# A change to a kernel

A Trainium2 kernel in raw Bass. Each change is traced through the code before it is run; then its result is given, and at the end why.

## The inputs

From the reference program:

~~~python
D_MODEL = 1024
BATCH = 1
SEQ = 256
DEPTH = 2
CTX_LEN = 256
GRID_W = 64
N_MOD = 9
D_FF = 2816
FFN_RES = 0.5
POOL_WIDTH = 256
POOL_WINDOWS = (2, 4, 8, 16)
POOL_GROUP = POOL_WIDTH // 4
DN_HEADS = 4
DN_DK = 64
DN_DV = 64
DN_CONV = 5
DN_CHUNK = 64
DN_QK = DN_HEADS * DN_DK
DN_VW = DN_HEADS * DN_DV
DN_CONV_CH = 2 * DN_QK + DN_VW
ATT_HEADS = 8
ATT_KV = 2
ATT_GROUP = ATT_HEADS // ATT_KV
ATT_HD = 64
ATT_BLOCK = 128
ROPE_BASE = 10000.0
N_BRANCH = 3
MIX_WIDTH = POOL_WIDTH + DN_VW + ATT_HEADS * ATT_HD
IN_SPLITS = (POOL_WIDTH, DN_CONV_CH, DN_VW, 4 * DN_HEADS,
             ATT_HEADS * ATT_HD, ATT_KV * ATT_HD, ATT_KV * ATT_HD, N_BRANCH * D_MODEL)
IN_COLS = POOL_WIDTH + DN_CONV_CH + DN_VW + 4 * DN_HEADS + ATT_HEADS * ATT_HD + 2 * ATT_KV * ATT_HD + N_BRANCH * D_MODEL
kernel_name = "hybrid_pool_deltanet_gqa_prefix_dit"
F32 = jnp.float32
_drawn_inputs = setup_inputs
def setup_inputs(seed: int = 0) -> dict:
    key = jax.random.key(seed)
    ks = iter(jax.random.split(key, 40))
    D = D_MODEL
    nrm = lambda shape, scale: jax.random.normal(next(ks), shape, F32) * scale
    gain = lambda shape: 1.0 + nrm(shape, 0.02)
    a_log = jnp.log(jax.random.uniform(next(ks), (DEPTH, 2, DN_HEADS), F32, 1.0, 16.0))
    dt = jnp.exp(jax.random.uniform(next(ks), (DEPTH, 2, DN_HEADS), F32, np.log(1e-3), np.log(1e-1)))
    dt_bias = dt + jnp.log(-jnp.expm1(-dt))
    w_branch = jnp.concatenate([nrm((DEPTH, POOL_WIDTH, D), POOL_WIDTH ** -0.5),
                                nrm((DEPTH, DN_VW, D), DN_VW ** -0.5),
                                nrm((DEPTH, ATT_HEADS * ATT_HD, D), (ATT_HEADS * ATT_HD) ** -0.5)], axis=1)
    return {
        "x": nrm((BATCH, SEQ, D), 1.0),
        "c": nrm((BATCH, D), 1.0),
        "ctx": nrm((BATCH, CTX_LEN, D), 1.0),
        "c_ctx": nrm((D,), 1.0),
        "w_ada": nrm((DEPTH, D, N_MOD * D), 0.5 * D ** -0.5),
        "b_ada": nrm((DEPTH, N_MOD * D), 0.02),
        "norm_ffn1": gain((DEPTH, D)),
        "w_ffn1_in": nrm((DEPTH, D, 2 * D_FF), D ** -0.5),
        "w_ffn1_out": nrm((DEPTH, D_FF, D), D_FF ** -0.5),
        "norm_mix": gain((DEPTH, D)),
        "w_in": nrm((DEPTH, D, IN_COLS), D ** -0.5),
        "pool_w": nrm((DEPTH, 4, POOL_GROUP, POOL_GROUP), POOL_GROUP ** -0.5),
        "pool_scale": gain((DEPTH, POOL_WIDTH)),
        "dn_conv": nrm((DEPTH, DN_CONV, DN_CONV_CH), DN_CONV ** -0.5),
        "dn_a_log": a_log,
        "dn_dt_bias": dt_bias,
        "dn_norm": gain((DEPTH, DN_DV)),
        "q_norm": gain((DEPTH, ATT_HD)),
        "k_norm": gain((DEPTH, ATT_HD)),
        "w_branch": w_branch,
        "w_out": nrm((DEPTH, D, D), D ** -0.5),
        "norm_ffn2": gain((DEPTH, D)),
        "w_ffn2_in": nrm((DEPTH, D, 2 * D_FF), D ** -0.5),
        "w_ffn2_out": nrm((DEPTH, D_FF, D), D_FF ** -0.5),
        "norm_final": gain((D,)),
    }
def setup_inputs(seed=0):
    import zlib
    import numpy as np
    out = dict(_drawn_inputs(seed))
    spreads = {}
    factors = {'norm_ffn1': 8.0,
     'norm_mix': 8.0,
     'pool_scale': 8.0,
     'dn_norm': 8.0,
     'q_norm': 8.0,
     'k_norm': 8.0,
     'norm_ffn2': 8.0,
     'norm_final': 2.794}
    for name, (base, spread) in spreads.items():
        noise = np.random.default_rng([zlib.crc32(name.encode()), seed]).standard_normal(out[name].shape)
        drawn = base * np.exp(spread * noise) if base else spread * noise
        out[name] = __import__('jax').numpy.asarray(drawn.astype(out[name].dtype))
    for name, factor in factors.items():
        out[name] = (out[name] * factor).astype(out[name].dtype)
    return out
~~~

## The kernel

This version passes the check below. Parts that the changes do not touch are left out, as marked.

~~~python
from contextlib import ExitStack
import numpy as np
import concourse.bass as bass
from concourse import mybir
F32 = mybir.dt.float32
F32R = mybir.dt.float32r
ACT = mybir.ActivationFunctionType
ALU = mybir.AluOpType
AXX = mybir.AxisListType.X
P = 128
D = 1024
KD = D // P
LAT, CTX = 256, 256
TOK = LAT + CTX
TT = TOK // P
DEPTH = 2
FF = 2816
KF = FF // P
GRID_W = 64
WINDOWS = (2, 4, 8, 16)
HEADS = 4
HD = 64
QH = 8
TAPS = 5
EPS = 1e-6
N_MOD = 9
ADA = N_MOD * KD
OFF_POOL, OFF_QKV, OFF_Z, OFF_BA, OFF_AQ, OFF_AK, OFF_AV, OFF_GATE = 0, 256, 1024, 1280, 1296, 1808, 1936, 2064
CHUNKS = ((0, 6), (6, 12), (12, 17), (17, 22))
N_FFN = 2 * KF + 4 * KD
N_PROJ = 16
N_MIX = N_PROJ + 4 * KD + KD
FFN_BASE = (0, N_FFN + N_MIX, 2 * N_FFN + N_MIX, 3 * N_FFN + 2 * N_MIX)
MIX_BASE = (N_FFN, 3 * N_FFN + N_MIX)
FFN_STAGE = (0, 2, 3, 5)
# ... lines 36 to 41 stand in the diff
ADA_FIRST = 2 * KD
ADA_REST = DEPTH * ADA - ADA_FIRST
ADA_ROUNDS = (KF + KD - 2, KF + 1, KF // 2 + 2)
ADA_BASE = (0, KF + KD - 2, 2 * KF + KD - 1)
assert 2 * sum(ADA_ROUNDS) == ADA_REST
V_ADA, V_N1, V_NM, V_N2, V_PS, V_CONV, V_DN, V_QN, V_KN = 0, 72, 80, 88, 96, 98, 128, 129, 130
N_VEC = 131
LEVELS = (16, 32, 64)
SUB = LEVELS[0]
QUAD = 2 * SUB
PREP_UNITS = ((6, 6), (5, 6))
SPREAD, PACKED = 5, 2
NAT = (4 * QH, 2 * QH)
N_GATE = 3 * KD
GATE_BLOCK, BRANCH_BLOCK = N_PROJ, N_PROJ + N_GATE
SUM_POINTS, NORM_POINTS, LAST_POINTS = 3, 9, 2
LAST_UNITS = (4, 6)
Y_ORDER = (0, 1, 4, 5, 6, 7, 2, 3)
Y_EARLY = 6
POOL_POINTS = (4, 2)
QKV_TILES = (2, 3, 4, 5, 0, 1)
PREP_POINTS = 4
SCAN_UNITS = ((1, 2, 0, 2, 0, 2, 0), (2, 3, 2, 3, 0, 3, 0))
SCAN_POINTS = len(SCAN_UNITS[0])
DELTA_POINTS = PREP_POINTS + 1 + SCAN_POINTS
NORM_ORDER = (4, 5, 6, 7, 8, 0, 1, 2, 3)
def gate_plan(l):
    units = [KD] * SUM_POINTS + [2] * NORM_POINTS + [2] * POOL_POINTS[l] + [(1, 2)[l]] * NAT[l]
    rest = N_GATE * KD - sum(units) - sum(LAST_UNITS) - 2 * sum(SCAN_UNITS[l])
    for w in range(2):
        n = rest * (w + 1) // 2 - rest * w // 2
        units += [PREP_UNITS[l][w]] * PREP_POINTS + [n - PREP_UNITS[l][w] * PREP_POINTS] + list(SCAN_UNITS[l])
    units += LAST_UNITS
    return [sum(units[:i]) for i in range(len(units) + 1)]
def gates_finished(l, p):
    if p < 0 or p + 1 >= len(gate_plan(l)):
        return range(0)
    return range(gate_plan(l)[p] // KD, gate_plan(l)[p + 1] // KD)
def pool_point(l, i):
    return SUM_POINTS + NORM_POINTS + i
def head_point(l, n):
    return pool_point(l, POOL_POINTS[l]) + n
def delta_point(l, w, i):
    return head_point(l, NAT[l]) + w * DELTA_POINTS + i
C_ID, C_SWAP, C_HEADS = 0, 128, 256
N_KEEP = 384
C_TRI, C_LV = N_KEEP, N_KEEP + 256
C_COS = C_LV + len(LEVELS) * 2 * 64
C_SIN = C_COS + LAT
C_MIN = C_SIN + LAT
C_LOW = C_MIN + 2 * P
C_HALF = C_LOW + SUB * SUB
N_CONST = N_KEEP + 2 * D
C_IDR = C_HALF + 8
assert C_IDR + P <= N_CONST
NEVER = -2.0 ** 100
def build_program(nc, a):
    with ExitStack() as ctx:
        def sb(name, shape, dt=F32, at=ctx):
            return at.enter_context(nc.sbuf_tensor(name, shape, dt))
        def sem(name):
            return ctx.enter_context(nc.semaphore(name))
        class Signal:
            def __init__(self, name, *per_layer):
                self.sem = sem(name)
                self.before = [sum(per_layer[:i]) for i in range(len(per_layer))]
            def at(self, layer, n):
                return self.before[layer] + n
        ones = sb("ones", [P, P])
        eps_col = sb("eps_col", [P, 1])
        one_col = sb("one_col", [P, 1])
        vecs = sb("vecs", [P, DEPTH, N_VEC])
        nfin = sb("nfin", [P, KD])
        c_in = sb("c_in", [P, KD, 2])
        c_act = sb("c_act", [P, KD, 2])
        ada_sum = sb("ada_sum", [P, 4])
        scale_first = sb("scale_first", [P, KD, 2])
        sb("pad_rows", [P, 8])
# ... lines 120 to 127 stand in the diff
        w_hi = sb("w_hi", [P, RING, KD * P], F32R)
        ada = sb("ada", [P, 2, KD * P])
        buf_a = sb("buf_a", [P, 2, TOK])
        buf_b = sb("buf_b", [P, 2, TOK])
        rms = sb("rms", [P, TOK])
        inv = sb("inv", [P, TOK])
        consts = sb("consts", [P, N_KEEP])
        with ExitStack() as s:
            c_wide = sb("c_wide", [P, 2, D], at=s)
        with ExitStack() as s:
            masks_r = sb("masks_r", [P, N_CONST - N_KEEP], F32R, at=s)
        ident_r = masks_r[:, C_IDR - N_KEEP:C_IDR - N_KEEP + P]
        masks = sb("masks", [P, N_CONST - N_KEEP])
        gate_sums = nc.dram_tensor("gate_sums", (DEPTH, N_GATE, P, TOK), F32, kind="Internal")
        mod_rest = sb("mod_rest", [P, ADA_REST // 2, 4])
        mod = sb("mod", [P, DEPTH, ADA, 2])
        gain = sb("gain", [P, DEPTH, 3, KD, 2])
        ident = consts[:, C_ID:C_ID + P]
        swap = consts[:, C_SWAP:C_SWAP + P]
        head_ones = consts[:, C_HEADS:C_HEADS + P]
        cos = masks[:, C_COS - N_KEEP:C_COS - N_KEEP + LAT]
        sin = masks[:, C_SIN - N_KEEP:C_SIN - N_KEEP + LAT]
        def tri(d):
            return masks[:, d * P:(d + 1) * P]
        low_mask = masks[:, C_LOW - N_KEEP:C_HALF - N_KEEP]
        def side_rows(z):
            return masks[:, C_HALF - N_KEEP + 2 + z:C_HALF - N_KEEP + 3 + z]
        def minus_rows(h, r):
            return masks[r, C_HALF - N_KEEP + 4 + h:C_HALF - N_KEEP + 5 + h]
        def half_rows(h, r):
            return masks[r, C_HALF - N_KEEP + 2 + h:C_HALF - N_KEEP + 3 + h]
        def mask_never(d):
            return masks_r[:, C_MIN - N_KEEP + d * P:C_MIN - N_KEEP + (d + 1) * P].rearrange(
                "p (o n) -> p o n", o=1).to_broadcast([P, 4, P])
        def mask_level(i):
            return masks[:, C_LV - N_KEEP + i * P:C_LV - N_KEEP + (i + 1) * P].rearrange(
                "p (z o n) -> p z o n", z=2, o=1).to_broadcast([P, 2, 4, 64])
        with ExitStack() as s:
            ada_first = sb("ada_first", [P, ADA_FIRST, KD * P], at=s)
# ... lines 167 to 174 stand in the diff
        qkvT = sb("qkvT", [P, 6, TOK], at=mixer)
        s = ExitStack()
        pre = sb("pre", [P, 2, 2, LAT + 4], at=s)
        conv = sb("conv", [P, 2, TOK], at=s)
        kT = sb("kT", [P, TOK], at=s)
        v_nat = sb("v_nat", [P, TT, P], at=s)
        pool_nat = sb("pool_nat", [P, TT, 2 * P], at=s)
        pool_mats = sb("pool_mats", [P, 2, 4, LAT], at=s)
        pooled = sb("pooled", [P, 2, 2, LAT], at=s)
        prob = sb("prob", [P, 2, TOK], at=s)
        probT = sb("probT", [P, 2, TOK], at=s)
        w_pool = sb("w_pool", [P, 2, HD], at=s)
        ba_rowsT = sb("ba_rowsT", [P, TOK], at=s)
        sb("pad_ba", [P, 2416], at=s)
        ba_raw = sb("ba_raw", [P, KD * P], at=s)
        ba_hi = sb("ba_hi", [P, KD * P], F32R, at=s)
        ba_lo = sb("ba_lo", [P, KD * P], F32R, at=s)
        s.close()
        s = ExitStack()
        k_nat = sb("k_nat", [P, TT, 2 * P], at=s)
        amT = sb("amT", [P, 16, P], at=s)
        tm = sb("tm", [P, 16, P], at=s)
        qkm = sb("qkm", [P, 16, P], at=s)
        q_dec = sb("q_dec", [P, 2, TOK], at=s)
        em = sb("em", [P, 2, 4, P], at=s)
        eg = sb("eg", [P, 2, 4, P], at=s)
        wT = sb("wT", [P, 2, TT, P], at=s)
        state = sb("state", [P, 2, 2, HD], at=s)
        vnew = sb("vnew", [P, 2, 2, HD], at=s)
        ba = sb("ba", [P, TT, 16], at=s)
        ba_rows = sb("ba_rows", [P, 16], at=s)
        beta = sb("beta", [P, TT, 8], at=s)
        beta_minus = sb("beta_minus", [P, TT, 8], at=s)
        gdt = sb("gdt", [P, TT, 8], at=s)
        g_abs = sb("g_abs", [P, TT, 8], at=s)
        g_log = sb("g_log", [P, TT, 8], at=s)
        neg_a = sb("neg_a", [P, 8], at=s)
        g_cum = sb("g_cum", [P, 2, TT, 4], at=s)
        g_exp = sb("g_exp", [P, 2, TT, 4], at=s)
        g_end = sb("g_end", [P, 2, TT, 4], at=s)
        g_state = sb("g_state", [P, 2, 2, TT], at=s)
        stat = sb("stat", [P, 2, 4], at=s)
        g_minus = sb("g_minus", [P, 2, TT, 4], at=s)
        sb("pad", [P, 104], at=s)
        um = sb("um", [P, 16, P], at=s)
        xm = sb("xm", [P, 16, HD], at=s)
        vd_nat = sb("vd_nat", [P, TT, 2 * P], at=s)
        y = sb("y", [P, KD, TOK], at=s)
        s.close()
        oT = qkvT[:, 4:6, :]
        ke = xm
        sub = xm[:, :, :].rearrange("p q n -> p (q n)")
        sub_pack, sub_sum, sub_t, sub_raw = sub[:, 0:512], sub[:, 0:256], sub[:, 256:512], sub[:, 512:1024]
        sub_part, sub_back = sub_raw, sub_raw
        quads = [slice(q * QUAD, (q + 1) * QUAD) for q in range(P // QUAD)]
        def packed(h, q):
            r = quads[q]
            out = []
            for e in range(2):
                c = q * QUAD + e * SUB
                to = sub_pack[r, :].rearrange("p (i z t e) -> p e z t i", z=2, t=8, e=2)[:, e, :, 4 * h:4 * h + 4, :]
                old = amT[r, 4 * h:4 * h + 4, c:c + SUB].rearrange("p (o t) n -> p o t n", o=1)
                out.append((to, old.to_broadcast([QUAD, 2, 4, SUB]), minus_rows(e, r)))
            return out
        def sub_halves(r0, rows, c0, cols, row_step=SUB, col_step=1):
            return bass.AP(xm, 2 * P + r0 * SUB + c0, [[8 * P, P], [(SUB + 1) * SUB // 2, 2], [row_step, rows], [col_step, cols]])
        def sub_terms(at, left):
            if left:
                return bass.AP(xm, at, [[8 * P, P], [SUB, SUB // 2], [0, SUB // 2], [1, SUB // 2]])
            return bass.AP(xm, at, [[8 * P, P], [0, SUB // 2], [1, SUB // 2], [SUB, SUB // 2]])
        def turned_back(q, h):
            r = quads[q]
            c = q * QUAD + h * SUB
            return (tm[r, :, c:c + SUB], sub_back[r, :].rearrange("p (x t h) -> p t x h", t=16, h=2)[:, :, :, h],
                    half_rows(h, r))
        def t_mat(d, q):
            return tm[:, 8 * (1 - d) + q, :]
        def t_old(b, q, n):
            return bass.AP(tm, q * P + b, [[16 * P, P], [8 * P - b, 2], [2 * b, n * 64 // b], [1, b]])
        def t_bank(d, h):
# ... lines 255 to 266 left out
        ps = ctx.enter_context(nc.psum_tensor("ps", [P, 8, 512], F32))
# ... lines 268 to 272 left out
        s_raw = [sem(f"raw_loaded{i}") for i in range(RING)]
# ... lines 274 to 434 left out
        def proj_bank(n):
            return n if n < RING else n % 2
# ... lines 437 to 459 left out
        def _(sp):
# ... lines 461 to 470 left out
            def load(j, b, src, cols=KD * P, wait=True):
                if wait:
                    sp.wait_ge(s_pe, b - RING + 1)
                sp.dma_start(raw[:, j, 0:cols], src).then_inc(s_raw[j], 16)
            def ffn(f):
# ... lines 476 to 481 left out
                with sp.Fori(1 if f == 0 else 0, KF // 2) as it:
                    up(it)
                with sp.Fori(0, KD) as i:
                    for j, (k0, k1) in enumerate(CHUNKS):
                        load(j, b0 + 2 * KF + 4 * i + j, a["w_down"][f, i, :, k0 * P:k1 * P], (k1 - k0) * P)
            def mix(l):
# ... lines 488 to 499 left out
                for n in range(RING):
# ... lines 501 to 508 left out
                for n in range(RING, N_PROJ):
                    load(n % RING, b0 + n, a["w_proj"][l, n])
                for g in range(N_GATE + 4):
                    src = a["w_gate"][l, g] if g < N_GATE else a["w_merge"][l, g - N_GATE]
                    load(g % RING, b0 + GATE_BLOCK + g, src)
# ... lines 514 to 518 left out
                for m in range(4, 2 * KD):
                    src = a["w_merge"][l, m] if m < KD else a["w_out"][l, m - KD]
                    load(m % RING, b0 + BRANCH_BLOCK + m, src)
# ... lines 522 to 534 left out
        def _(pool):
# ... lines 536 to 632 left out
            with pool.Fori(1, KF) as r:
                load_ada(r)
            for k in range(KD):
                if k < KD - 2:
                    load_ada(KF + k)
# ... lines 638 to 652 left out
        def _(act):
# ... lines 654 to 669 left out
            def cast(j, cols=KD * P):
                return act.activation(w_hi[:, j % RING, 0:cols], raw[:, j, 0:cols], ACT.Copy)
            def landed(j, base, it=0):
                act.wait_ge(s_raw[j], 16 * (base // RING + 1) + 16 * it)
            def norm(s, l, which, n):
# ... lines 675 to 698 left out
                for k in range(KD):
# ... lines 700 to 707 left out
                    act.activation(h_hi[:, k, 0:n], buf_b[:, k % 2, 0:n], ACT.Copy).then_inc(s_hhi, 1)
                    if k == KD - 3 and s in FFN_STAGE:
                        casts(2, 4)
            def split_norm(s, l, which):
# ... lines 712 to 732 left out
                def upper(p, k):
                    c = part_cols(s, p, TOK)
                    act.wait_ge(s_act, shifted[k])
                    act.activation(h_hi[:, k, c], norm_slot(k)[:, c], ACT.Copy).then_inc(s_hhi, 1)
# ... lines 737 to 759 left out
            def ffn(f):
                n = n_tok(f)
                b0, p0 = FFN_BASE[f], f * KF
                def finish(q, j):
# ... lines 764 to 766 left out
                    def upper():
                        act.wait_ge(s_mul, p0 + q + 1)
                        act.activation(a_hi[:, q, 0:n], buf_b[:, j, 0:n], ACT.Copy).then_inc(s_ahi, 1)
                    return silu, upper
                def pair(q, j, it=0):
                    silu, upper = finish(q - 1, 1 - j)
                    silu()
                    for m in range(2):
                        landed(2 * (1 - j) + m, b0 + RING, it)
# ... lines 776 to 778 left out
                def down(i, j):
                    k0, k1 = CHUNKS[j]
                    landed(j, b0 + 2 * KF, i)
# ... lines 782 to 784 left out
                with act.Fori(0, KF // 2 - 1) as it:
                    pair(2 * it + 1, 1, it)
                    pair(2 * it + 2, 0, it)
                silu, upper = finish(KF - 2, 0)
# ... lines 789 to 792 left out
                silu, upper = finish(KF - 1, 1)
# ... lines 794 to 797 left out
                with act.Fori(1, KD) as i:
                    for j in range(RING):
                        down(i, j)
            def mixer_act(l):
# ... lines 802 to 831 left out
                def block(n):
                    landed(n % RING, b0 + n - n % RING)
                    cast(n % RING).then_inc(s_hi, 1)
# ... lines 835 to 862 left out
                def y_upper(j):
                    k = Y_ORDER[j]
                    act.activation(a_hi[:, KD + k, 0:no], y[:, k, 0:no], ACT.Copy).then_inc(yhi.sem, 1)
                for n in range(N_PROJ + 3):
                    if n >= RING:
# ... lines 868 to 1038 left out
                for i in range(KD):
# ... lines 1040 to 1043 left out
                    act.activation(a_hi[:, i, 0:no], buf_b[:, 0, 0:no], ACT.Copy).then_inc(mhi.sem, 1)
# ... lines 1045 to 1060 left out
        def _(vec):
# ... lines 1062 to 1098 left out
            def norm(s, n, final=False):
# ... lines 1100 to 1122 left out
                for k in range(KD):
# ... lines 1124 to 1126 left out
                    vec.tensor_tensor(h_lo[:, k, 0:n], buf_b[:, k % 2, 0:n], h_hi[:, k, 0:n].bitcast(F32),
# ... lines 1128 to 1130 left out
            def split_norm(s):
# ... lines 1132 to 1164 left out
                def rest(p, k):
                    c = part_cols(s, p, TOK)
                    vec.wait_ge(s_hhi, KD * part(s, p) + k + 1)
                    vec.tensor_tensor(h_lo[:, k, c], norm_slot(k)[:, c], h_hi[:, k, c].bitcast(F32),
# ... lines 1169 to 1202 left out
            def lower(j, b, cols=KD * P):
                vec.wait_ge(s_hi, b + 1)
                vec.tensor_tensor(w_lo[:, j % RING, 0:cols], raw[:, j, 0:cols],
                                  w_hi[:, j % RING, 0:cols].bitcast(F32), ALU.subtract).then_inc(s_lo, 1)
# ... lines 1207 to 1212 left out
            def ffn(f):
                n, l, which = n_tok(f), f // 2, 2 * (f % 2)
                b0, p0 = FFN_BASE[f], f * KF
# ... lines 1216 to 1220 left out
                def hidden_lower(q, j):
                    vec.wait_ge(s_ahi, p0 + q + 1)
                    vec.tensor_tensor(a_lo[:, q, 0:n], buf_b[:, j, 0:n], a_hi[:, q, 0:n].bitcast(F32),
# ... lines 1224 to 1246 left out
                bd = b0 + 2 * KF
# ... lines 1248 to 1253 left out
                with vec.Fori(0, KF // 2 - 1) as it:
# ... lines 1255 to 1257 left out
                multiply(KF - 2, 0)
                if f < 3:
                    r = r0 + (KF - 2 if f < 2 else KF // 2 - 1)
                    modulate(r, 0)
                    modulate(r, 1)
                hidden_lower(KF - 2, 0)
                down(0, 1)
                multiply(KF - 1, 1)
                hidden_lower(KF - 1, 1)
                if f == 0:
                    modulations(0, 2, 3)
                if f < 2:
                    modulate(r0 + KF - 1, 0)
                    modulate(r0 + KF - 1, 1)
                down(0, 2)
                down(0, 3)
                if f == 0:
                    modulate(KF, 0)
                    modulate(KF, 1)
# ... lines 1277 to 1288 left out
                turn(0, 1, KF + 1 if f == 0 else ADA_BASE[1] + KF if f == 1 else ADA_BASE[2] + KF // 2 if f == 2 else None)
                with vec.Fori(1, KD // 2 - 1) as it:
                    turn(it, 0, KF + 2 * it if f == 0 else None)
                    turn(it, 1, KF + 2 * it + 1 if f == 0 else None)
                turn(KD // 2 - 1, 0, ADA_BASE[2] + KF // 2 + 1 if f == 2 else None)
# ... lines 1294 to 1299 left out
            def mixer_vec(l):
# ... lines 1301 to 1322 left out
                def gates(p):
                    for g in gates_finished(l, p - 1):
                        lower((g + 3) % RING, b0 + GATE_BLOCK + g + 3)
                for n in range(N_PROJ + 3):
                    if n >= RING:
                        lower(n % RING, b0 + n)
# ... lines 1329 to 1508 left out
                def y_lower(j):
                    k = Y_ORDER[j]
                    vec.wait_ge(yhi.sem, yhi.at(l, j + 1))
                    vec.tensor_tensor(a_lo[:, KD + k, 0:no], y[:, k, 0:no], a_hi[:, KD + k, 0:no].bitcast(F32),
                                      ALU.subtract).then_inc(ylo.sem, 1)
                for w in range(2):
# ... lines 1515 to 1528 left out
                    for i, b in enumerate(LEVELS):
# ... lines 1530 to 1539 left out
                        for n in late[i:i + 1]:
                            lower(n % RING, b0 + n)
# ... lines 1542 to 1607 left out
                for i in range(KD):
# ... lines 1609 to 1614 left out
                    lower((i + 3) % RING, bm + i + 3)
                    vec.wait_ge(mhi.sem, mhi.at(l, i + 1))
                    vec.tensor_tensor(a_lo[:, i, 0:no], buf_b[:, 0, 0:no], a_hi[:, i, 0:no].bitcast(F32),
                                      ALU.subtract).then_inc(mlo.sem, 1)
                bo = bm + KD
                for i in range(KD if l else SPLIT_OUT):
                    vec.wait_ge(s_pe, bo + i + 1)
                    add_to_x(i, 7 * i if i < 2 else 4 + i % 2, no, l, 1).then_inc(outd.sem, 1)
                    if i + 3 < KD:
                        lower((i + 3) % RING, bo + i + 3)
# ... lines 1625 to 1652 left out
        def _(pe):
# ... lines 1654 to 1717 left out
            def products(out, rows_hi, rows_lo, j, k, i, n, first, last):
                wh, wl = w_hi[:, j % RING, k * P:(k + 1) * P], w_lo[:, j % RING, k * P:(k + 1) * P]
                c = n if isinstance(n, slice) else slice(0, n)
                pe.matmul(out, wh, rows_hi[:, i, c], start=first, stop=False)
                pe.matmul(out, wh, rows_lo[:, i, c], start=False, stop=False)
                return pe.matmul(out, wl, rows_hi[:, i, c], start=False, stop=last)
            def dense(j, b, bank, n, hi=h_hi, lo=h_lo, at=0):
# ... lines 1725 to 1728 left out
            def first_four(s, b):
                lag = 3
                for p in range(2):
                    c = part_cols(s, p, TOK)
                    def product(m, k):
                        return products(ps[:, m, c], h_hi, h_lo, m, k, k, c, k == 0, k == KD - 1)
# ... lines 1735 to 1751 left out
                    for m in range(2, RING):
# ... lines 1753 to 1758 left out
                            ins.then_inc(s_pe, 1)
            def first_two(s, b, n):
                pe.wait_ge(s_lo, b + 2)
                for k in range(KD):
                    pe.wait_ge(s_h, KD * part(s) + k + 1)
                    for m in range(2):
                        ins = products(ps[:, m, 0:n], h_hi, h_lo, m, k, k, n, k == 0, k == KD - 1)
                        if k == KD - 1:
                            ins.then_inc(s_pe, 1)
            def ffn(f):
                n, s = n_tok(f), FFN_STAGE[f]
                b0, p0 = FFN_BASE[f], f * KF
                def up(q, j):
                    for m in range(2):
                        dense(2 * j + m, b0 + 2 * q + m, 2 * j + m, n).then_inc(s_pe, 1)
                if NORM_PARTS[s] == 2:
                    first_four(s, b0)
                else:
                    first_two(s, b0, n)
                    up(1, 1)
                with pe.Fori(1, KF // 2) as it:
                    for j in range(2):
                        pe.wait_ge(s_mul, p0 + 2 * it + j - 1)
                        up(2 * it + j, j)
                def down(it, j):
                    i = 2 * it + j
                    if not (f == 0 and isinstance(it, int)):
                        pe.wait_ge(s_down, KD * f + i - 1)
                    for m, (k0, k1) in enumerate(CHUNKS):
                        if isinstance(it, int) and i == 0:
                            pe.wait_ge(s_alo, p0 + k1)
                        pe.wait_ge(s_lo, b0 + 2 * KF + 4 * i + m + 1)
                        for k in range(k0, k1):
                            ins = products(ps[:, 4 + j, 0:n], a_hi, a_lo, m, k - k0, k, n, k == 0, k == KF - 1)
                        ins.then_inc(s_pe, 1)
                down(0, 0)
                down(0, 1)
                if f == 3:
                    with pe.Fori(1, KD // 2) as it:
                        down(it, 0)
                        down(it, 1)
                    return
                with pe.Fori(1, KD // 2 - 1) as it:
                    down(it, 0)
                    down(it, 1)
                i, s = KD - 1, (1, 3, 4)[f]
                bd = b0 + 2 * KF + 4 * i
                pe.wait_ge(s_down, KD * f + i - 2)
                for m, (k0, k1) in enumerate(CHUNKS):
                    pe.wait_ge(s_lo, bd - 4 + m + 1)
                    for k in range(k0, k1):
                        ins = products(ps[:, 4, :], a_hi, a_lo, m, k - k0, k, TOK, k == 0, k == KF - 1)
                    ins.then_inc(s_pe, 1)
                pe.wait_ge(s_down, KD * f + i - 1)
                c = part_cols(s, 0, TOK)
                for m, (k0, k1) in enumerate(CHUNKS):
                    pe.wait_ge(s_lo, bd + m + 1)
                    for k in range(k0, k1):
                        ins = products(ps[:, 5, c], a_hi, a_lo, m, k - k0, k, c, k == 0, k == KF - 1)
                ins.then_inc(s_half, 1)
                pe.wait_ge(s_down, KD * f + i)
                c = part_cols(s, 1, TOK)
                for m, (k0, k1) in enumerate(CHUNKS):
                    for k in range(k0, k1):
                        ins = products(ps[:, 4, c], a_hi, a_lo, m, k - k0, k, c, k == 0, k == KF - 1)
                        if k == 3:
                            part_sums(s, 0)
                        if k == 8:
                            part_spread(s, 0)
                    ins.then_inc(s_pe, 1)
            def mixer_pe(l):
                b0, no = MIX_BASE[l], (TOK, LAT)[l]
                first_four(MIX_STAGE[l], b0)
                def head_sum(i, n, bank):
                    pe.wait_ge(hsq.sem, hsq.at(l, i + 1))
                    for t in range(n // P):
                        c = root_cols(l, i) + 2 * t
                        ins = pe.matmul(ps[:, bank, c:c + 2], buf_a[:, i % 2, t * P:(t + 1) * P],
                                        head_ones[:, 0:P:HD], start=True, stop=True)
                    ins.then_inc(hsum.sem, 1)
# ... lines 1839 to 1847 stand in the diff
                    tok = conv_tok(l, n) if n < 6 else TOK if n < 8 else no
                    dense(n, b0 + n, proj_bank(n), tok).then_inc(s_pe, 1)
                    if 9 <= n < 12:
                        m = n - 2
                        pe.wait_ge(evac.sem, evac.at(l, m + 1))
                        for t in range((TOK if m == 7 else no) // P):
                            ins = pe.transpose(ps[:, m - 5, t * P:(t + 1) * P],
                                               channel_rows(m)[:, t * P:(t + 1) * P], ident)
                        ins.then_inc(tkt.sem, 1)
                    if n == 6:
                        pe.wait_ge(bat.sem, bat.at(l, 1))
                        for t in range(TT):
                            ins = pe.transpose(ps[:, 6, t * 16:(t + 1) * 16], ba_rowsT[0:16, t * P:(t + 1) * P],
                                               ident[0:16, 0:16])
                        ins.then_inc(bax.sem, 1)
                    if n >= 9:
                        head_sum(n - 9, norm_tok(l, n - 9), 5)
                def gates(p):
                    plan = gate_plan(l)
                    for c in range(plan[p], plan[p + 1]):
                        g, k = divmod(c, KD)
                        b = b0 + GATE_BLOCK + g
                        if k == 0:
                            pe.wait_ge(s_lo, b + 1)
                            if g >= 2:
                                pe.wait_ge(gev.sem, gev.at(l, g - 1))
                            else:
                                pe.wait_ge(bae.sem, bae.at(l, 1))
                        ins = products(ps[:, 6 + g % 2, 0:no], h_hi, h_lo, g, k, k, no, k == 0, k == KD - 1)
                        if k == KD - 1:
                            ins.then_inc(s_pe, 1)
                def spread(i, j, n):
                    if 4 <= j < 9:
                        pe.wait_ge(hn.sem, hn.at(l, j - 3))
                    for t in range(n // P):
                        c = root_cols(l, i) + 2 * t
                        for e in range(2):
                            ins = pe.matmul(ps[e * HD:(e + 1) * HD, spread_bank(j), t * P:(t + 1) * P],
                                            inv[:, c + e:c + e + 1].to_broadcast([P, HD]), ident, start=True, stop=True)
                    ins.then_inc(hbc.sem, 1)
                def rotate(i):
                    pe.wait_ge(hn.sem, hn.at(l, i - 3))
                    if i >= 6:
                        pe.wait_ge(rop.sem, rop.at(l, i - 5))
                    src = kT[:, 0:LAT] if i == 4 else y[:, i - 1, 0:LAT]
                    pe.matmul(ps[:, 2 + i % 2, 0:LAT], swap, src, start=True, stop=True).then_inc(swp.sem, 1)
                pe.wait_ge(s_mask, 16 * (l + 1))
                gates(0)
                head_sum(7, no, 5)
                gates(1)
                head_sum(8, no, 5)
                gates(2)
                pe.wait_ge(evac.sem, evac.at(l, N_PROJ))
                pe.wait_ge(tke.sem, tke.at(l, 3))
                pe.wait_ge(hin.sem, hin.at(l, 1))
                for j, i in enumerate(NORM_ORDER):
                    spread(i, j, norm_tok(l, i))
                    if 1 <= j <= 5:
                        rotate(NORM_ORDER[j - 1])
                    gates(SUM_POINTS + j)
                pe.wait_ge(s_pm, 32 * (l + 1))
                pe.wait_ge(hn.sem, hn.at(l, 8))
                for s in range(no // LAT):
                    if s:
                        pe.wait_ge(pl2.sem, pl2.at(l, s))
                    for g in range(4):
                        r = slice((g % 2) * HD, (g % 2 + 1) * HD)
                        for kt in range(2):
                            ins = pe.matmul(ps[r, 4, (g // 2) * LAT:(g // 2 + 1) * LAT],
                                            pool_nat[:, 2 * s + kt, g * HD:(g + 1) * HD], pool_mats[:, kt, g, :],
                                            start=(kt == 0), stop=(kt == 1))
                    ins.then_inc(pl1.sem, 1)
                    gates(pool_point(l, 2 * s))
                    pe.wait_ge(pl2.sem, pl2.at(l, s + 1))
                    if s:
                        pe.wait_ge(pl4.sem, pl4.at(l, s))
                    for g in range(4):
                        r = slice((g % 2) * HD, (g % 2 + 1) * HD)
                        ins = pe.matmul(ps[r, 5, (g // 2) * LAT:(g // 2 + 1) * LAT], w_pool[r, g // 2, :],
                                        pooled[r, s, g // 2, :], start=True, stop=True)
# ... lines 1928 to 2117 left out
                def branch(i, k0, k1):
                    bank = 3 * (i % 2) + (0 if k0 < 2 else 1 if k0 < 4 else 2)
                    for k in range(k0, k1):
                        ins = products(ps[:, bank, 0:no], a_hi, a_lo, i, k, KD + k, no, k == k0, k == k1 - 1)
# ... lines 2122 to 2145 left out
                for i in range(2):
                    pe.wait_ge(s_lo, bo + i + 1)
                    for k in range(KD - 1):
                        products(ps[:, 7 * i, 0:no], a_hi, a_lo, i, k, k, no, k == 0, False)
                pe.wait_ge(mlo.sem, mlo.at(l, KD))
                for i in range(2):
                    products(ps[:, 7 * i, 0:no], a_hi, a_lo, i, KD - 1, KD - 1, no, False, True).then_inc(s_pe, 1)
                for i in range(2, KD if l else SPLIT_OUT):
                    pe.wait_ge(outd.sem, outd.at(l, i - 1))
                    dense(i, bo + i, 4 + i % 2, no, a_hi, a_lo).then_inc(s_pe, 1)
                if l:
                    return
                for p in range(2):
                    c = part_cols(2, p, TOK)
                    for i in range(SPLIT_OUT, KD):
# ... lines 2161 to 2166 left out
                        for k in range(KD):
                            ins = products(ps[:, out_bank(i, p), c], a_hi, a_lo, i, k, k, c, k == 0, k == KD - 1)
# ... lines 2169 to 2223 left out
def lay_out(v):
# ... lines 2225 to 2236 left out
    for l in range(DEPTH):
        for n in ("1", "2"):
            u = blocks(v[f"w_ffn{n}_in"][l])
            ups.append(np.stack([u[:KF], u[KF:]], 1).reshape(2 * KF, P, KD * P))
# ... lines 2241 to 2282 left out
~~~

## The check

Each version is built for the chip and then run in the instruction-level simulator with its race detector on. The run must end, and the outputs must be finite and agree with the reference within bounds. A version can fail by a data race, a semaphore race, a deadlock, NaN or inf, wrong values, a read of memory that it has not written, or a refusal by the build. The simulator fills memory that was never written with NaN and refuses most reads of bytes that still belong to an earlier tile.

## Change 1, to the kernel above

~~~diff
--- before.py
+++ after.py
@@ -36,6 +36,7 @@
 MIX_STAGE = (1, 4)
 STAGE_BASE = (FFN_BASE[0], MIX_BASE[0], FFN_BASE[1], FFN_BASE[2], MIX_BASE[1], FFN_BASE[3])
 RING = 4
+H_GAP, A_GAP = 32, 20
 SPLIT_STAGES = (1, 2, 3, 4)
 NORM_PARTS = (1, 2, 2, 2, 2, 1, 1)
 SPLIT_OUT = 5
@@ -120,8 +121,8 @@
         x = sb("x", [P, KD, TOK])
         with ExitStack() as s:
             gate_in = sb("gate_in", [P, 4, 3, TOK], at=s)
-        h_hi = sb("h_hi", [P, KD, TOK], F32R)
-        h_lo = sb("h_lo", [P, KD, TOK], F32R)
+        h_hi = sb("h_hi", [P, KD, TOK + H_GAP], F32R)
+        h_lo = sb("h_lo", [P, KD, TOK + H_GAP], F32R)
         with ExitStack() as s:
             raw = sb("raw", [P, RING, KD * P], at=s)
         w_lo = sb("w_lo", [P, RING, KD * P], F32R)
@@ -167,8 +168,8 @@
             ada_rows = sb("ada_rows", [P, 2, TOK], at=s)
             first_sq = sb("first_sq", [P, KD, TOK], at=s)
         with ExitStack() as s:
-            a_hi = sb("a_hi", [P, KF, TOK], F32R, at=s)
-            a_lo = sb("a_lo", [P, KF, TOK], F32R, at=s)
+            a_hi = sb("a_hi", [P, KF, TOK + A_GAP], F32R, at=s)
+            a_lo = sb("a_lo", [P, KF, TOK + A_GAP], F32R, at=s)
         with ExitStack() as s:
             out_t = sb("out_t", [P, KD, LAT], at=s)
         mixer = ctx.enter_context(ExitStack())
@@ -1839,9 +1840,9 @@
                 pe.wait_ge(bal.sem, bal.at(l, 1))
                 for k in range(KD):
                     wh, wl = ba_hi[:, k * P:(k + 1) * P], ba_lo[:, k * P:(k + 1) * P]
-                    pe.matmul(ps[:, 6, :], wh, h_hi[:, k, :], start=(k == 0), stop=False)
-                    pe.matmul(ps[:, 6, :], wh, h_lo[:, k, :], start=False, stop=False)
-                    ins = pe.matmul(ps[:, 6, :], wl, h_hi[:, k, :], start=False, stop=(k == KD - 1))
+                    pe.matmul(ps[:, 6, :], wh, h_hi[:, k, 0:TOK], start=(k == 0), stop=False)
+                    pe.matmul(ps[:, 6, :], wh, h_lo[:, k, 0:TOK], start=False, stop=False)
+                    ins = pe.matmul(ps[:, 6, :], wl, h_hi[:, k, 0:TOK], start=False, stop=(k == KD - 1))
                 ins.then_inc(bap.sem, 1)
                 for n in range(RING, N_PROJ):
                     pe.wait_ge(evac.sem, evac.at(l, n - 1))
~~~

### Trace

1. Hunks in diff order.
 - Constants: `H_GAP, A_GAP = 32, 20` are added.
 - `h_hi` and `h_lo`: the row goes from 512 to 544 words, so the pitch goes from 2048 to 2176 bytes and each tensor from 16384 to 17408.
 - `a_hi` and `a_lo`: the row goes to 532 words, so the pitch is 2128 and each tensor goes from 45056 to 46816. They stand in a closed `ExitStack`, so later tensors reuse their bytes.
 - Mixer PE: three moving operands change from `[:, k, :]` to `[:, k, 0:TOK]` on bank 6. No semaphore changes.

2. Matmul widths. `ps[:, 6, :]` is 512 fp32, one bank. Without the slice the moving operand would be 544 wide; `0:TOK` keeps 512. The other printed users already slice: `rows_hi[:, i, c]` with `c = slice(0, n)`, `h_hi[:, k, 0:n]`, `h_hi[:, k, c]`, `a_hi[:, q, 0:n]`, `a_hi[:, KD + k, 0:no]`. Each remains one unit-step row starting on a 4-byte multiple, which is legal for a 4-byte dtype. `dense` has its body left out; its defaults pass `h_hi, h_lo` with an `n`, and it presumably ends in `products`.

3. Are gap words ever read? In the printed lines the largest column bound is `TOK`, so the last 32 or 20 words of a row are neither written nor read. No NaN arises from them there.

4. Space, in bytes per partition. Small tensors ahead of `x`: ones 512, eps_col 4, one_col 4, vecs 1048, nfin 32, c_in 64, c_act 64, ada_sum 16, scale_first 64, pad_rows 32, in all 1840. Then x 16384, h pair 34816, w_lo 16384, w_hi 16384, ada 8192, buf_a and buf_b 8192, rms and inv 4096, consts 1536, masks 8192, mod_rest 1024, mod 1152, gain 384. The base of the overlaid region is 118576.

5. The overlaid region, with offsets from that base. The second mixer group: qkvT ends at 12288, k_nat 16384, amT 24576, tm 32768, qkm 40960, q_dec 45056, em 49152, eg 53248, wT 57344, state and vnew 59392. Small tensors through `g_minus` end at 60992, `pad` at 61408, um 69600, xm 73696, vd_nat 77792, y 94176. The new `a_lo` ends at 93632, below 94176, so only the h pair raises the peak. Total: 118576 + 94176 = 212752. The Trainium skill's SBUF page gives about 208 KiB usable. That leaves about 80. Rounding odd sizes to 32 adds 28 + 28 + 8 + 16 = 80, still inside. The allocator's rounding is not printed, so a small space risk stays.

6. `gate_in` is 24576 bytes over `h_hi`. It covered all of `h_hi` and half of `h_lo`; it now covers 17408 and 7168 of `h_lo`. Does an earlier `h` row become exposed? Each gate block reads every k of both tensors (`products(..., h_hi, h_lo, g, k, k, ...)`), so all rows die together after the last gate. The 34816-byte pair still contains `gate_in`; `w_lo` does not move into it.

7. Start of the run: ada_first 0–65536, ada_rows to 69632, first_sq to 86016, now under different `a` rows. `a_hi` row 0 is written only after `s_mul`, which follows the first up product, which follows all of `h`. ada_first and first_sq feed that norm. Uses of `ada_rows` are left out. `out_t` (0–8192) lies within the first four `a_hi` rows as before, and the final norm needs the last down product.

8. The mixer reuses `a` rows under a live mixer layout. `y_upper` writes `a_hi[:, KD + k]`, rows 8–15. Before: 16384–32768, exactly amT and tm. Now row 8 begins at 17024 and row 15 at 31920, with data to 33968. So row 15 enters qkm by 1200 bytes in layer 0, and by 176 in layer 1, where `no` is 256. `Y_ORDER` puts k = 7 at position 5, inside `Y_EARLY = 6`.

9. Is qkm still live then? Its shape suggests the scan's within-chunk product, read until the last scan step. If the ACT engine splits row 15 while that scan runs, this is an unordered write against a PE read. The call sites of `y_upper`, and the waits before them, are left out. The printed lines neither order nor disorder this pair.

10. `y_lower` writes `a_lo` rows 8–15. Before: 61440–77824. Now row 8 is at 63840, row 12 at 72352, row 14 at 76608 and row 15 at 78736 to 80784. Rows 8 and 9 stay in um; rows 12–14 lie in xm and vd_nat; rows 14 and 15 enter y. `ke = xm` belongs to the delta work. Lower splits of k = 4..7 already landed on xm and vd_nat, which suggests the early splits follow the last scan. In that case qkm would be dead too; this is inference.

11. Does the new overlap damage y? y[0] is 77792–79840, y[1] ends at 81888. Row 14 hits y[0]; row 15 hits y[0] and y[1]. `Y_ORDER` splits k = 0 and 1 first. The ACT reads precede `vec.wait_ge(yhi.sem, yhi.at(l, j + 1))`; the VectorE reads are earlier on the same engine, and any wait between them and the writes is left out. y[2], split last, begins at 81888, above 80784. That overlap likely closes.

12. Merge writes `a_hi` rows 0–7, data to 16944, and `a_lo` rows 0–7, 46816–63760. Neither reaches row 8 (17024 and 63840), still read by `branch`. The em, eg, wT and um bytes belong to finished delta work once a full branch product exists.

13. FFN to mixer: the last down product reads every `a` row up to k = 21 for the second token part, so rows die together as before. The scratch behind `norm_slot` is left out.

14. Weighing: printed operands are legal, the space sum fits narrowly, and no semaphore count moves. The riskiest new access is `a_hi` row 15 over qkm; no printed line closes it, but the placement of the lower splits speaks for a time after the scan. The nearest printed closure is the `yhi` wait for the y overlap. The forecast is a narrow pass; the leading alternative is a race on qkm, then a refusal for space.

Verdict before the run: it passes the check (chance of passing: 60 in 100).

### Result

The version failed with a data race.

~~~text
RaceCondition: Single-core race (core 0)
READ(qkm) without proper synchronization with prior op WRITE(a_hi) which is Activation instruction #473, but this READ is only synchronized with Activation instructions through #469.
Prior Instruction I-2142 : ACT Activation out=[dt.float32r@a_hi_set+7980:[[11704, 128], [1, 512]]] in=[dt.float32@y_set+3584:[[4096, 128], [1, 512]], 0, 1, 0] func=ActivationFunctionType.Copy  update:S[y_hi_ready]++1
Current Instruction I-10076 :  PE Matmult out=[dt.float32@ps_set+2560:[[4096, 64], [1, 128]]] in=[dt.float32@qkm_set:[[2048, 128], [1, 128]], dt.float32@vnew_set:[[256, 128], [1, 64]]] start_tensor_calc=False stop_tensor_calc=True tile_size=(128, 64) tile_position=(0, 0) 
~~~

## Trying a fix

Steps 8 and 9 found it. The write `a_hi`+7980 is 15 × 532, row 15, fed by `y`+3584, k = 7; the PE read is `qkm` with `vnew`. ACT #473 exceeds the synchronized #469. Row 15 needs a late tile: k = 3 trades rows with k = 7.

~~~diff
--- before.py
+++ after.py
@@ -60,4 +60,5 @@
 Y_ORDER = (0, 1, 4, 5, 6, 7, 2, 3)
 Y_EARLY = 6
+Y_ROW = (8, 9, 10, 15, 12, 13, 14, 11)
 POOL_POINTS = (4, 2)
 QKV_TILES = (2, 3, 4, 5, 0, 1)
@@ -864,5 +865,5 @@
                 def y_upper(j):
                     k = Y_ORDER[j]
-                    act.activation(a_hi[:, KD + k, 0:no], y[:, k, 0:no], ACT.Copy).then_inc(yhi.sem, 1)
+                    act.activation(a_hi[:, Y_ROW[k], 0:no], y[:, k, 0:no], ACT.Copy).then_inc(yhi.sem, 1)
                 for n in range(N_PROJ + 3):
                     if n >= RING:
@@ -1511,5 +1512,5 @@
                     k = Y_ORDER[j]
                     vec.wait_ge(yhi.sem, yhi.at(l, j + 1))
-                    vec.tensor_tensor(a_lo[:, KD + k, 0:no], y[:, k, 0:no], a_hi[:, KD + k, 0:no].bitcast(F32),
+                    vec.tensor_tensor(a_lo[:, Y_ROW[k], 0:no], y[:, k, 0:no], a_hi[:, Y_ROW[k], 0:no].bitcast(F32),
                                       ALU.subtract).then_inc(ylo.sem, 1)
                 for w in range(2):
@@ -2120,5 +2121,5 @@
                     bank = 3 * (i % 2) + (0 if k0 < 2 else 1 if k0 < 4 else 2)
                     for k in range(k0, k1):
-                        ins = products(ps[:, bank, 0:no], a_hi, a_lo, i, k, KD + k, no, k == k0, k == k1 - 1)
+                        ins = products(ps[:, bank, 0:no], a_hi, a_lo, i, k, Y_ROW[k], no, k == k0, k == k1 - 1)
                     return ins
                 gates(delta_point(l, 2, 0))
~~~

Tile 3, last in `Y_ORDER`, likely comes out of the finished scan, so its write of row 15 should follow the `qkm` reads. Early tile 7 now takes row 11, over the ends of `amT` and the start of `tm`; `amT` there was formerly written late only. Its `a_lo` row lies in `xm`, bytes already taken by earlier splits. Space and counts stay. A left-out user of `KD + k`, or `um` live under `a_lo` row 9, could still fail. Chance of passing: 72 in 100.

The patched version passed the check.

The pass confirms that tile 3's write of row 15 is ordered after the `qkm` reads, which the try inferred from `Y_ORDER`, and that the narrow space sum builds; it was not run on a chip. The patch cures the race with both gaps kept, though row 15 still overlaps `qkm`. "bytes already taken by earlier splits" holds for the 512-word layout; here `a_lo` row 12 begins at 72352, above row 11's end, 72272.

## Why change 1 failed

The Trainium skill's architecture page gives the rule: engines run in parallel, and unsynchronised access to the same memory is a real hazard. Before the change the early upper splits needed no wait for the scan's reads of `qkm`, because eight 512-word rows filled `amT` and `tm` to the byte and stopped where `qkm` begins. A chip could multiply split `y` values in place of `qkm` (not run).

The trace in hindsight. Steps 8 and 9 found the exact pair. Step 10 then talked it away: lower splits on `xm` and `vd_nat` suggested that "the early splits follow the last scan". That took the time of `y_lower` for the time of `y_upper`. `y_lower` waits for `yhi`, so it bounds the upper split from one side only and may trail it.

Printed lines pointed the other way. `w_branch` joins pool (256), delta (256) and attention (512), so `y` rows 2 and 3 are the delta result. `Y_ORDER` puts them last, and `Y_EARLY = 6` likely counts the six that do not need it, k = 7 included. Those splits have no data reason to wait for the scan. Rows 8 to 15 fitting `amT` and `tm` to the byte suggested the same: the old layout kept these splits off `qkm`.

Step 14 therefore ranked the race below a pass. Its other fear, space, did not occur: the patched version keeps the same sum, 212752 bytes before rounding, and it built.

To carry over. When a tensor that shares bytes with others through a closed `ExitStack` gets a wider row, recompute every row that is written while another tensor on its new bytes may still be in use. An overlap that ended exactly on a boundary should be taken as relied upon until an order between the write and that neighbour's last reader is found.
